# A change to a kernel

A Trainium2 kernel in raw Bass. Each change is traced through the code before it is run; then its result is given, and at the end why.

## The inputs

From the reference program:

~~~python
D_MODEL = 1024
BATCH = 1
SEQ = 512
DEPTH = 1
GRID_W = 64
CTX_LEN = 256
EPS = 1e-6
N_MOD = 6
HG_HEADS = 8
HG_DK = 128
HG_DV = 128
HG_WIDTH = HG_HEADS * HG_DK
HG_CHUNK = 32
CONV_WIDTH = D_MODEL
CONV_K = 3
N_HEADS = 16
N_KV_HEADS = 4
HEAD_DIM = 64
GQA_GROUP = N_HEADS // N_KV_HEADS
ATTN_WIDTH = N_HEADS * HEAD_DIM
KV_WIDTH = N_KV_HEADS * HEAD_DIM
Q_BLOCK = 128
ROPE_THETA = 10000.0
ATTN_SCALE = HEAD_DIM ** -0.5
N_BRANCHES = 3
IN_SPLITS = (HG_WIDTH,) * 5 + (CONV_WIDTH,) * 3 + (ATTN_WIDTH, KV_WIDTH, KV_WIDTH) + (D_MODEL,) * N_BRANCHES
IN_WIDTH = 5 * HG_WIDTH + 3 * CONV_WIDTH + ATTN_WIDTH + 2 * KV_WIDTH + N_BRANCHES * D_MODEL
N_EXPERTS = 16
EXPERT_FF = 1024
CAPACITY_FACTOR = 2
CHUNK = 64
MIX_WIDTH = D_MODEL
POOL_WIDTH = MIX_WIDTH // 2
POOL_WINDOWS = (2, 4, 8, 16)
POOL_GROUPS = len(POOL_WINDOWS)
POOL_GROUP_DIM = POOL_WIDTH // POOL_GROUPS
DN_WIDTH = MIX_WIDTH - POOL_WIDTH
DN_HEADS = 4
DN_HEAD_DIM = DN_WIDTH // DN_HEADS
CONV_K_2 = 4
def setup_inputs(seed=0):
    out = dict(first_inputs(seed))
    for name, value in second_inputs(seed + 1).items():
        if name != "x":
            out[name + "_2"] = value
    return out
def setup_inputs(seed=0):
    import zlib
    import numpy as np
    out = dict(_drawn_inputs(seed))
    spreads = {}
    factors = {'ctx': 6.029,
     'c_ctx': 2.868,
     'hg_norm_g': 4.095,
     'q_norm_g': 8.0,
     'k_norm_g': 8.0,
     'dt_bias_2': 64.0,
     'dn_out_norm_g_2': 4.206,
     'norm_xattn_g_2': 8.0,
     'mem_norm_g_2': 8.0,
     'a_log_2': 8.0,
     'norm_mlp_g_2': 6.505}
    for name, (base, spread) in spreads.items():
        noise = np.random.default_rng([zlib.crc32(name.encode()), seed]).standard_normal(out[name].shape)
        drawn = base * np.exp(spread * noise) if base else spread * noise
        out[name] = jnp.asarray(drawn.astype(out[name].dtype))
    for name, factor in factors.items():
        out[name] = (out[name] * factor).astype(out[name].dtype)
    return out
~~~

## The kernel

This version passes the check below. Parts that the changes do not touch are left out, as marked.

~~~python
from contextlib import ExitStack
import numpy as np
import concourse.bass as bass
from concourse import mybir
F32 = mybir.dt.float32
I32 = mybir.dt.int32
ALU = mybir.AluOpType
ACT = mybir.ActivationFunctionType
AX = mybir.AxisListType.X
P = 128
D = 1024
KC = D // P
S = 512
C = 256
T = C + S
LT, CT_ = S // P, C // P
# ... lines 17 to 21 left out
NE, CAP = 16, 64
# ... lines 23 to 71 left out
CONST_COLS, CONST, CONST_HEAD, CONST_SMALL = layout()
def view(ap, offset, dims):
    return bass.AP(ap.tensor, ap.offset + offset, [tuple(ap.ap[0])] + [tuple(d) for d in dims])
def bcast(ap, n):
    return ap.unsqueeze(len(ap.shape)).to_broadcast(list(ap.shape) + [n])
def bmid(ap, n):
    return view(ap, 0, [(0, n), tuple(ap.ap[-1])])
# ... lines 79 to 84 left out
    def take(self, *dims):
        n = int(np.prod(dims))
        assert self.at + n <= self.hi, (self.at, n, self.hi)
        ap = self.arena[:, self.at:self.at + n]
        self.at += n
        if len(dims) == 2:
            ap = ap.rearrange("p (a b) -> p a b", a=dims[0])
        if len(dims) == 3:
            ap = ap.rearrange("p (a b c) -> p a b c", a=dims[0], b=dims[1])
        return ap
class WeightStream:
# ... lines 96 to 121 left out
    def load(self, eng, name, then=None, between={}):
        ph = self.phases[name]
        n = len(ph["units"])
        for u, (src, dst, _, _) in enumerate(ph["units"]):
# ... lines 126 to 131 left out
        if ph["iters"] > 1:
            with eng.Fori(1, ph["iters"]) as i:
                for u, (src, dst, _, _) in enumerate(ph["units"]):
# ... lines 135 to 140 left out
        pe.wait_ge(self.full[s], i * (16 * per) + (ph["full"][s] + 16 * (ph["slots"][:u].count(s) + 1)))
    def dst(self, name, u):
        return self.phases[name]["units"][u][1]
def mixed_block_kernel(nc, A, out):
    ctx = ExitStack()
    with ctx:
        sems = {}
        def sem(name):
            if name not in sems:
# ... lines 150 to 158 stand in the diff
            return sem(once_at[name][0])
        def await_once(eng, name):
            group, n = once_at[name]
            eng.wait_ge(sem(group), n)
        COLS = 53000
        arena = ctx.enter_context(nc.sbuf_tensor("arena", [P, COLS], F32))
        psum = ctx.enter_context(nc.psum_tensor("psum", [P, 8, BANK], F32))
        fix = Carve(arena, 0, 5230)
# ... lines 167 to 170 left out
        ident, ones, ones_half, rot = (const(n) for n in ("ident", "ones", "ones_half", "rot"))
        cos, sin, eps, slots = (const(n) for n in ("cos", "sin", "eps", "slots"))
# ... lines 173 to 175 left out
        silu_c = fix.take(KC, 2)
        mod = fix.take(48, 2)
        scale1 = fix.take(KC, 2)
        scale2 = fix.take(KC)
# ... lines 180 to 183 left out
        mix_columns = fix.take(2, P)
        N1, N2G, HGN, FIN1, CONV1, ADAB, CVEC, QN, KN, DNN = 0, 8, 16, 24, 32, 56, 104, 120, 121, 122
        MIXN, XN, MEMN, MLPN, FIN2, PSC, CONV2 = 0, 8, 16, 24, 32, 40, 44
        SH_A, SC_A, G_A, SH_F, SC_F, G_F = range(6)
        lo = 5230
        XT = Carve(arena, lo, lo + 4096).take(KC, S)
        lo += 4096
        HT_LO = lo
# ... lines 192 to 202 left out
        RING_LO = COLS - 16384
        UNIT_LO = COLS - 8192
        EXTRA = (lo, RING_LO)
# ... lines 206 to 227 left out
        rows2 = stage.take(P)
# ... lines 229 to 231 left out
        c_exp = stage.take(2 * KC)
# ... lines 233 to 266 left out
        def sp_setup_late(sp):
            assert sp_rows(sp, rows2, ROWS2, sem("rows2_in")) == N_ROWS2
# ... lines 269 to 283 left out
        def pe_setup(pe):
            pe.wait_ge(sem("consts_in"), 16)
            pe.wait_ge(sem("rows1_in"), 16 * N_ROWS1)
            pe.transpose(psum[:, 7, 0:123], rows1[0:123, :], ident[0:123, 0:123]).then_inc(once("rows1_turned"), 1)
# ... lines 288 to 291 left out
            pe.transpose(psum[:, 7, 128:128 + 92], rows2[0:92, :], ident[0:92, 0:92]).then_inc(once("rows_turned"), 1)
# ... lines 293 to 298 left out
        def dve_turn_tile(dve, t):
            at_ = (t * P + C) % T
            dve.wait_ge(sem("turned"), t + 1)
            dve.tensor_copy(HT[:, :, at_:at_ + P], turn_bank(t).rearrange("p (k n) -> p k n", k=KC)).then_inc(sem("turn_out"), 1)
        def dve_setup(dve):
            dve.memset(psum[:, 4:7, :], 0.0)
            dve.drain()
            await_once(dve, "rows1_turned")
# ... lines 307 to 310 left out
            await_once(dve, "c_exp")
# ... lines 312 to 315 left out
            dve.tensor_tensor(silu_c.rearrange("p k w -> p w k"), c_exp.rearrange("p (w k) -> p w k", w=2),
                              vec1[:, CVEC:CVEC + 16].rearrange("p (w k) -> p w k", w=2), ALU.mult)\
               .then_inc(once("silu_c"), 1)
            dve_turn_tile(dve, 1)
            await_once(dve, "rows_turned")
# ... lines 321 to 323 left out
        def act_unit_tile(act, t):
# ... lines 325 to 332 left out
            act.activation(x_unit[:, t, :], token_tile(t), ACT.Identity, scale=root).then_inc(sem("x_unit"), 1)
        def act_setup(act):
# ... lines 335 to 339 left out
            act.activation(c_exp, vec1[:, CVEC:CVEC + 16], ACT.Exp, scale=-1.0).then_inc(once("c_exp"), 1)
# ... lines 341 to 349 left out
        def pe_mod_first(pe, k):
            if k == 0:
                await_once(pe, "silu_c")
# ... lines 353 to 379 left out
        def dve_mod_add(dve, r):
            dve.wait_ge(sem("mod_turned"), r + 1)
            turned = psum[:, 7, :].rearrange("p (c j w) -> p c j w", c=4, j=4)
            bias = vec1[:, ADAB + 16 * r:ADAB + 16 * r + 16].rearrange("p (j c) -> p c j", j=4)
# ... lines 384 to 387 left out
        def dve_mod(dve):
# ... lines 389 to 407 left out
        NORMS = []
        def norm(src, dst, n, scale, shift, bank, work, ready, folded, squares=None, parts=1):
            NORMS.append(dict(src=src, dst=dst, n=n, scale=scale, shift=shift, bank=bank, work=work, ready=ready,
                              folded=folded, squares=dst if squares is None else squares, parts=parts))
            return len(NORMS) - 1
        def sums_until(m):
            return sum(z["parts"] for z in NORMS[:m])
        def folds(m):
            return sum(z["folded"] for j, z in enumerate(NORMS[:m]) if j != n_mix)
# ... lines 417 to 420 left out
        def act_square_chunk(act, m, k):
            z = NORMS[m]
            act.wait_ge(sem(z["ready"](k)[0]), z["ready"](k)[1])
            act.activation(z["squares"][:, k, :], z["src"][:, k, :], ACT.Square).then_inc(sem("squares"), 1)
        def act_root(act, m, bias=None):
            z = NORMS[m]
            r = z["work"][:, 0:z["n"]]
            act.wait_ge(sem("sums"), sums_until(m) + 1)
            act.activation(r, psum[:, z["bank"], 0:z["n"]], ACT.Ln, bias=eps if bias is None else bias, scale=1.0 / D)
            act.drain()
            act.activation(r, r, ACT.Exp, scale=-0.5).then_inc(sem("roots"), 1)
# ... lines 432 to 435 left out
        def dve_fold(dve, m, k):
            z = NORMS[m]
            dve.wait_ge(sem("squares"), KC * m + k + 1)
            dve.tensor_tensor(z["squares"][:, 0, :], z["squares"][:, 0, :], z["squares"][:, k, :], ALU.add)
            dve.drain()
            if k == KC - 2:
                dve.sem_inc(sem("folded"), 1)
        def pe_norm(pe, m):
            z = NORMS[m]
            chunks = (0, KC - 1) if z["folded"] else range(KC)
            if z["folded"]:
                pe.wait_ge(sem("folded"), folds(m) + 1)
            for k in chunks:
                pe.wait_ge(sem("squares"), KC * m + k + 1)
                mm = pe.matmul(psum[:, z["bank"], 0:z["n"]], ones, z["squares"][:, k, :], start=(k == 0), stop=(k == KC - 1))
            mm.then_inc(sem("sums"), 1)
        def dve_norm(dve, m):
            z = NORMS[m]
            r = z["work"][:, 0:z["n"]]
            dve.wait_ge(sem("roots"), sums_until(m) + 1)
            for k in range(KC):
                ins = dve.scalar_tensor_tensor(z["dst"][:, k, :], z["src"][:, k, :], z["scale"](k), r, ALU.mult, ALU.mult)
                if z["shift"] is None:
                    ins.then_inc(sem("normed"), 1)
# ... lines 460 to 463 left out
        def dve_shift(dve, z, k):
            dve.drain()
            dve.tensor_scalar(z["dst"][:, k, :], z["dst"][:, k, :], z["shift"](k), None, ALU.add).then_inc(sem("normed"), 1)
        def normed(eng, m, k):
            eng.wait_ge(sem("normed"), KC * m + k + 1)
        def dve_first(dve):
            for w, at_, end in ((0, C, T), (1, 0, C)):
                for k in range(KC):
                    dve.tensor_scalar(HT[:, k, at_:end], HT[:, k, at_:end], scale1[:, k, w:w + 1],
                                      mod[:, SH_A * KC + k, w:w + 1], ALU.mult, ALU.add).then_inc(sem("first_normed"), 1)
# ... lines 474 to 476 left out
            dve.sem_inc(once("ht_sums"), 1)
# ... lines 478 to 581 left out
        def act_hg_copy(act, i, g):
# ... lines 583 to 585 left out
            if is_first(i) and g == 0:
                act.activation(hq_o[:, 0:S], psum[:, 0, :], ACT.Copy)
                act.activation(hq_o[:, S:2 * S], psum[:, 1, :], ACT.Copy).then_inc(sem("hq_copied"), 1)
# ... lines 589 to 699 left out
        def act_turn_keys(act, i):
            act.wait_ge(sem("keys_turned"), i)
            for b in range(3):
                m = 4 if b < 2 else 2
                ins = act.activation(hw_kt[:, 4 * b:4 * b + m, :],
# ... lines 705 to 749 left out
        def pe_hg(pe):
# ... lines 751 to 813 left out
        def dve_hg(dve):
# ... lines 815 to 943 left out
        def dve_item_done(dve, n):
# ... lines 945 to 967 left out
            if what != "query":
                at_ = C if what == "lat" else 0
# ... lines 970 to 981 left out
        def act_swap(act, n):
            c, what = ITEMS[n]
            m, at_ = item_cols(n), C if what == "lat" else 0
            act.wait_ge(sem("swapped"), n + 1)
            for half in range(2):
                rows = slice(64 * half, 64 * half + 64)
                ins = act.activation(a_k[2 * c + 1 - half][rows, at_:at_ + m], psum[rows, item_bank(n), 0:m], ACT.Copy)
            ins.then_inc(sem("swap_out"), 1)
# ... lines 990 to 1009 left out
        def pe_tail(pe):
# ... lines 1011 to 1057 left out
        def dve_tail(dve):
# ... lines 1059 to 1107 left out
        def turned_copy(eng, s, half):
# ... lines 1109 to 1114 left out
            ins = eng.tensor_copy(dst, src) if half else eng.activation(dst, src, ACT.Copy)
            ins.then_inc(sem(f"turned_out_{half}"), 1)
# ... lines 1117 to 1128 left out
        def act_values(act, q):
            act.wait_ge(sem("weighted"), q + 1)
            act.activation(cT[:, q, :], psum[:, values_place(q), :], ACT.Copy).then_inc(sem("attended"), 1)
# ... lines 1132 to 1152 left out
        def pe_gate(pe, q, phase):
            u = unit_of_fill(q, 0)
            wa, wb = gate_weights(q)
            sums = gate_sums(q)
# ... lines 1157 to 1184 left out
        def act_gate_copy(act, q):
# ... lines 1186 to 1188 left out
            act.activation(gate_a, psum[:, 6, 0:HALF], ACT.Copy).then_inc(sem("gate_copied"), 1)
# ... lines 1190 to 1208 left out
        def act_gate(act, q):
# ... lines 1210 to 1215 left out
            act.activation(m, m, ACT.Exp, scale=-1.0).then_inc(sem("gate_out"), 2)
# ... lines 1217 to 1242 left out
        def pe_attn(pe):
# ... lines 1244 to 1276 left out
        def dve_attn(dve):
# ... lines 1278 to 1352 left out
        def pe_merge(pe):
            pe.wait_ge(sem("branch_out"), FILLED - 1)
            pe_values(pe, PAIRS_Q - 1)
            for n, (kind, c) in enumerate(MERGE):
# ... lines 1357 to 1365 left out
                if n == 2:
                    pe.wait_ge(sem("turn_out"), NT + KC)
                    await_once(pe, "ct_sums")
# ... lines 1369 to 1387 left out
        def act_merge(act):
            act_values(act, PAIRS_Q - 1)
            for n, (kind, c) in enumerate(MERGE):
# ... lines 1391 to 1394 left out
                act.activation(mg_a[n % 2], psum[:, 4 * (n % 2), 0:HALF], ACT.Copy).then_inc(sem("merge_copied"), 1)
                if kind == "g":
                    m = mg_gate[c % 2]
                    act.wait_ge(sem("merge_out"), n + 1)
                    if c >= 2:
                        act.wait_ge(sem("yt_sums"), c - 1)
                    act.activation(m, mg_o[n % 2], ACT.Exp, scale=-1.0)
                    act.drain()
                    act.activation(m, m, ACT.Ln, bias=ones[:, 0:1])
                    act.drain()
                    act.activation(m, m, ACT.Exp, scale=-1.0).then_inc(sem("gate_out"), 1)
                if kind == "o":
                    act_square_chunk(act, n_ffn, 2 * c)
# ... lines 1408 to 1414 stand in the diff
                dve.wait_ge(sem("attended"), 2 * q + 2)
                token_sums(dve, cT[:, 2 * q:2 * q + 2, :], ct_t[:, q])
            dve.sem_inc(once("ct_sums"), 1)
            for n, (kind, c) in enumerate(MERGE):
                o, pair = mg_o[n % 2], slice(2 * c, 2 * c + 2)
                dve.wait_ge(sem("merge_copied"), n + 1)
                if n >= 2 and MERGE[n - 2][0] == "g":
                    dve.wait_ge(sem("gate_out"), FILLED + MERGE[n - 2][1] + 1)
                recombine(dve, 4 * (n % 2), mg_a[n % 2], mg_u, o)
# ... lines 1424 to 1432 left out
                    dve.tensor_tensor(y, y, o.rearrange("p (e n) -> p e n", e=2), ALU.add)
                    dve.drain()
                    token_sums(dve, y, yt_t[:, c])
                    dve.sem_inc(sem("yt_sums"), 1)
                if kind == "o":
                    for e in range(2):
                        dve_stream(dve, 2 * c + e, o[:, e * S:e * S + S])
                    for k in ((), (1,), (2, 3))[c]:
# ... lines 1441 to 1446 stand in the diff
                for k in ((4, 5), (6,))[e]:
                    dve_fold(dve, n_ffn, k)
        def dve_stream(dve, k, branch):
            dve.scalar_tensor_tensor(XT[:, k, :], branch, g_a[:, k:k + 1], stream[:, k, :], ALU.mult, ALU.add)\
               .then_inc(sem("w_out_out"), 1)
        def sp_await_w_out(sp):
            sp.wait_ge(sem("w_out_out"), KC)
        QUADS = [(0, 0), (0, 1), (3, 1), (2, 0), (1, 0), (2, 1), (3, 0)]
        def pe_seven(pe, wa, wb, sums, x, t, base, first, last, ready=None):
            for q in range(KC // 2):
# ... lines 1457 to 1459 left out
                terms = [(wa[:, e, :], x[:, e, 0:HALF]), (wa[:, o, :], x[:, o, 0:HALF]), (wb[:, o, :], t[:, q, 3, :]),
                         (sums[0][:, q, :], t[:, q, 0, :]), (sums[1][:, q, :], t[:, q, 2, :]),
                         (sums[2][:, q, :], t[:, q, 1, :]), (sums[3][:, q, :], x[:, o, HALF:S])]
                for m, (w, v) in enumerate(terms):
                    b, c = QUADS[m]
                    mm = pe.matmul(psum[:, base + b, c * HALF:(c + 1) * HALF], w, v, start=(first and q == 0 and m in (0, 2, 3, 4)),
                                   stop=(last and q == KC // 2 - 1), skip_group_check=True)
            return mm
        def weight_sums(eng, wa, wb, sums, formed):
            a, b = (w.rearrange("p (k h) n -> p h k n", h=2) for w in (wa, wb))
            eng.tensor_tensor(sums[0], b[:, 0], b[:, 1], ALU.add)
            eng.tensor_tensor(sums[2], a[:, 0], b[:, 0], ALU.subtract)
            eng.drain()
            eng.tensor_tensor(sums[1], sums[0], a[:, 0], ALU.subtract)
# ... lines 1474 to 1487 left out
        def recombine(dve, base, a, u, o):
# ... lines 1489 to 1491 left out
            dve.tensor_tensor(u[:, HALF:HALF + S].rearrange("p (j n) -> p j n", j=2),
                              psum[:, base + 2, :].rearrange("p (j n) -> p j n", j=2), bmid(u[:, 0:HALF], 2), ALU.add)
# ... lines 1494 to 1497 left out
        def act_quad(act, g, base, a):
            if g >= 2:
                act.wait_ge(sem("quad_out"), g - 1)
            act.activation(a, psum[:, base, 0:HALF], ACT.Copy).then_inc(sem("quad_copied"), 1)
# ... lines 1502 to 1505 left out
        h2T = Carve(arena, HT_LO, HT_LO + 4096).take(KC, S)
        n_ffn = norm(XT, h2T, S, lambda k: scale2[:, k:k + 1], lambda k: mod[:, SH_F * KC + k, 0:1], 4,
                     Carve(arena, EXTRA[0], EXTRA[1]).take(S), lambda k: ("w_out_out", k + 1), True)
        h2tok = yT.rearrange("p k n -> p (k n)").rearrange("p (t d) -> p t d", t=LT)
        PAIRS = NE // 2
        pairwise = Carve(arena, EXTRA[0], EXTRA[0] + 4096)
        ex = Carve(arena, HT_LO, HT_LO + 6144)
        ys = [pairwise.take(D) for _ in range(2)]
        turned_hot = [pairwise.take(S) for _ in range(2)]
        hot = [pairwise.take(LT, P) for _ in range(2)]
        xs = [ex.take(KC, P) for _ in range(2)]
        whot = [ex.take(LT, P) for _ in range(2)]
        rt = Carve(arena, EXTRA[0] + 4096, RING_LO)
        router = rt.take(KC, NE)
# ... lines 1520 to 1571 stand in the diff
            dve.tensor_tensor(aff, aff, bcast(aff_st[:, :, 0], NE), ALU.subtract)
            dve.drain()
            dve.sem_inc(once("logits_shifted"), 1)
            await_once(dve, "aff_exp")
            dve.tensor_reduce(aff_st[:, :, 0], aff, AX, ALU.add)
            dve.drain()
            dve.reciprocal(aff_st[:, :, 1], aff_st[:, :, 0])
            dve.drain()
            dve.tensor_tensor(aff, aff, bcast(aff_st[:, :, 1], NE), ALU.mult)
            dve.drain()
            dve.sem_inc(once("affinity"), 1)
            await_once(dve, "aff_turned")
            work = [row_work[0:NE, :], row_b[0:NE, :]]
            dve.tensor_copy(work[0], psum[0:NE, 6, :])
            dve.drain()
            for r in range(CAP // 8):
                dve.max(top8[0:NE, r, :], work[r % 2])
                dve.drain()
                dve.match_replace(work[(r + 1) % 2], top8[0:NE, r, :], work[r % 2], -1.0)
                dve.drain()
            chosen = row_b[0:NE, :]
            dve.tensor_scalar(chosen, work[0], 0.0, None, ALU.is_lt)
            dve.drain()
            dve.tensor_tensor_scan(row_work[0:NE, :], chosen, chosen, 0.0, ALU.add, ALU.max)
            dve.drain()
            dve.tensor_tensor(row_work[0:NE, :], row_work[0:NE, :], chosen, ALU.mult)
            dve.drain()
            dve.tensor_scalar(row_a[0:NE, :], row_work[0:NE, :], 1.0, None, ALU.subtract).then_inc(once("slots_row"), 1)
            await_once(dve, "slots_turned")
# ... lines 1601 to 1603 left out
        def dve_hot(dve, i):
# ... lines 1605 to 1607 left out
            for t in range(LT):
                dve.tensor_tensor(hot[i % 2][:, t, :].rearrange("p (e c) -> p e c", e=2), bmid(slots, 2),
                                  bcast(slotT[:, t, 2 * i:2 * i + 2], CAP), ALU.is_equal)
            dve.drain()
            dve.sem_inc(sem("one_hot"), 1)
            for t in range(LT):
                dve.tensor_tensor(whot[i % 2][:, t, :].rearrange("p (e c) -> p e c", e=2),
                                  hot[i % 2][:, t, :].rearrange("p (e c) -> p e c", e=2),
                                  bcast(aff[:, t, 2 * i:2 * i + 2], CAP), ALU.mult)
            dve.drain()
            dve.sem_inc(sem("weighted_hot"), 1)
        def pe_gather(pe, i, half):
            if half == 0:
                pe.wait_ge(sem("one_hot"), i + 1)
            if i == 0:
                pe.wait_ge(sem("htok_out"), 8)
            if i >= 2:
                pe.wait_ge(sem("scatter_out"), KC * (i - 2) + 7 + half)
            for k in range(4):
                for t in range(LT):
                    mm = pe.matmul(psum[:, 6 + half, k * P:(k + 1) * P], h2tok[:, t, (4 * half + k) * P:(4 * half + k + 1) * P],
                                   hot[i % 2][:, t, :], start=(t == 0), stop=(t == LT - 1))
            mm.then_inc(sem("gathered"), 1)
# ... lines 1631 to 1638 stand in the diff
                pe.wait_ge(sem("gather_out"), 2 * (i + 1) + 1)
            else:
                pe.wait_ge(sem("scatter_out"), KC * (i - 1) + 7)
            for t in range(LT):
                mm = pe.transpose(psum[:, 6, t * P:(t + 1) * P], whot[i % 2][:, t, :], ident)
            mm.then_inc(sem("hot_turned"), 1)
        def act_hot_turn(act, i):
            act.wait_ge(sem("hot_turned"), i + 1)
            act.activation(turned_hot[i % 2], psum[:, 6, :], ACT.Copy).then_inc(sem("hot_out"), 1)
        def scatter_bank(i, n):
            return (6, 7, 0, 1, 2, 3, 6, 7)[n] if i == PAIRS - 1 else 6 + n % 2
        def pe_scatter(pe, i, n):
# ... lines 1651 to 1653 left out
            if n == 1 and i < PAIRS - 1:
                pe.wait_ge(sem("gather_out"), 2 * (i + 1) + 2)
# ... lines 1656 to 1688 left out
        def pe_experts(pe):
            pe_gather(pe, 0, 0)
            pe_gather(pe, 0, 1)
            for i in range(PAIRS):
                pe.wait_ge(sem("gather_out"), 2 * i + 2)
# ... lines 1694 to 1731 left out
        def act_experts(act):
            act_gather(act, 0)
            for i in range(PAIRS):
                done(act, "experts", 0, PAIR_UNITS * i + 7)
                act.activation(e_gate, banks(0), ACT.Silu).then_inc(sem("expert_silu"), 1)
                for half in range(2):
                    act.wait_ge(sem("hidden_turned"), 2 * i + half + 1)
                    act.activation(e_hidT[:, 4 * half:4 * half + 4, :], psum[:, half, :].rearrange("p (c t) -> p c t", c=4),
                                   ACT.Copy).then_inc(sem("hidden_out"), 1)
# ... lines 1741 to 1744 left out
                act.activation(ys[i % 2], banks(4), ACT.Copy).then_inc(sem("ys_out"), 1)
        def dve_experts(dve):
# ... lines 1747 to 1763 left out
        after = Carve(arena, HT_LO + 4096, HT_LO + 6144)
        mix_sum = after.take(S)
        FOLDED = KC - 2
        fin_root = X2[:, KC - 1, :]
        fin_weight = vec1[:, FIN1:FIN1 + KC]
        def dve_mix_weights(dve):
# ... lines 1770 to 1777 left out
            dve.sem_inc(once("mix_columns"), 1)
        def dve_mix_fold(dve, k):
            dve.wait_ge(sem("squares"), KC * n_mix + k + 1)
# ... lines 1781 to 1786 left out
            if k == FOLDED - 1:
                dve.sem_inc(once("mix_folded"), 1)
        def pe_mix_norm(pe):
            await_once(pe, "mix_columns")
            await_once(pe, "mix_folded")
            pe.matmul(psum[:, 4, :], ones, mix_sum, start=True, stop=False)
            for n in range(KC - FOLDED):
                k = FOLDED + n
                pe.wait_ge(sem("squares"), KC * n_mix + k + 1)
                mm = pe.matmul(psum[:, 4, :], mix_columns[:, n, :], X2[:, k, :], start=False, stop=(k == KC - 1))
            mm.then_inc(sem("sums"), 1)
# ... lines 1798 to 1801 left out
        def dve_fin_fold(dve):
# ... lines 1803 to 1805 left out
            dve.sem_inc(once("fin_folded"), 1)
        def pe_fin_sum(pe, bank):
            await_once(pe, "fin_folded")
            pe.matmul(psum[:, bank, :], ones, X2[:, 0, :], start=True, stop=True).then_inc(once("fin_sum"), 1)
        def act_fin_root(act, bank):
            await_once(act, "fin_sum")
            act.activation(fin_root, psum[:, bank, :], ACT.Ln, bias=eps, scale=1.0 / D)
            act.drain()
            act.activation(fin_root, fin_root, ACT.Exp, scale=-0.5).then_inc(once("fin_root"), 1)
        def dve_fin_scale(dve):
            await_once(dve, "fin_root")
# ... lines 1817 to 1820 left out
        n_mix = norm(XT, hm, S, lambda k: mix_gain[:, k:k + 1], None, 4, after.take(S),
# ... lines 1822 to 1843 left out
        def sp_small2(sp):
# ... lines 1845 to 1850 left out
            at_, n_ = CONST_COLS["counts"]
            sp.dma_start(counts.rearrange("p a b -> p (a b)"), A["const_table"][:, at_:at_ + n_]).then_inc(sem("pool_in"), 16)
        def product(pe, name, i, u, x, bank, n=S, m=None):
# ... lines 1854 to 1861 left out
        def pe_in2(pe):
# ... lines 1863 to 1867 left out
            mm.then_inc(once("rows2"), 1)
# ... lines 1869 to 1871 left out
            await_once(pe, "fin_root")
            pe_rows_spread(pe)
            await_once(pe, "spread_copied")
            await_once(pe, "columns_copied")
# ... lines 1876 to 1891 left out
        def pe_rows_spread(pe):
            await_once(pe, "row_sums")
# ... lines 1894 to 1896 left out
            mm.then_inc(once("spread"), 1)
# ... lines 1898 to 1901 left out
            mm.then_inc(once("columns"), 1)
        def pe_l2_sum(pe, m):
# ... lines 1904 to 1906 left out
            pe.matmul(psum[:, 6 + m % 2, :], ones, l2_sq[m % 2], start=True, stop=True).then_inc(sem("l2_sum"), 1)
# ... lines 1908 to 1912 left out
        def act_in2(act):
            act.wait_ge(sem("gates_in"), 48)
            await_once(act, "rows2")
# ... lines 1916 to 1918 left out
            act.activation(head_par[GATE, 0:1], head_par[GATE, 0:1], ACT.Exp).then_inc(once("dt_added"), 1)
# ... lines 1920 to 1924 left out
            act.activation(row_e[GATE, :], row_e[GATE, :], ACT.Ln, bias=ones[GATE, 0:1]).then_inc(once("row_ln"), 1)
            act_fin_root(act, 3)
            await_once(act, "spread")
            act.activation(d_gc.rearrange("p (h t) x -> p h (t x)", h=DNH), psum[:, 2:6, :], ACT.Copy).then_inc(once("spread_copied"), 1)
            await_once(act, "d_factors")
# ... lines 1930 to 1932 left out
            await_once(act, "differences")
            act.activation(flat(d_c), flat(d_c), ACT.Abs)
            act.drain()
            act.activation(flat(d_c), flat(d_c), ACT.Exp, scale=-1.0).then_inc(once("decays"), 1)
# ... lines 1937 to 1946 left out
        def act_qkv_copy(act, n):
# ... lines 1948 to 1950 left out
            act.activation(cv_x[n % 2], psum[:, 2 + n % 2, :], ACT.Copy).then_inc(sem("qkv_out"), 1)
# ... lines 1952 to 1956 left out
        def act_l2_root(act, m):
# ... lines 1958 to 1962 left out
            act.activation(l2_rt[m % 2], l2_rt[m % 2], ACT.Exp, scale=-0.5).then_inc(sem("l2_root"), 1)
        def dve_in2(dve):
# ... lines 1965 to 1967 left out
            await_once(dve, "dt_added")
            t, e, g = row_t[GATE, :], row_e[GATE, :], row_g[GATE, :]
            await_once(dve, "row_ln")
# ... lines 1971 to 1976 left out
            dve.sem_inc(once("row_sums"), 1)
            dve_pool(dve, 0)
            dve_fin_scale(dve)
            await_once(dve, "columns")
            for m in range(2):
                ins = dve.tensor_copy(d_cols[:, m].rearrange("p h t -> p t h"),
                                      psum[:, 7 - m, 0:HTN].rearrange("p (t h) -> p t h", t=LT))
            ins.then_inc(once("columns_copied"), 1)
            await_once(dve, "spread_copied")
# ... lines 1986 to 1989 left out
            dve.sem_inc(once("d_factors"), 1)
            dve.tensor_tensor(d_c, d_gc, bcast(gcol, P), ALU.subtract)
            dve.drain()
            dve.sem_inc(once("differences"), 1)
            for gi in range(1, 4):
                dve_pool(dve, gi)
            for n in range(8):
# ... lines 1997 to 1999 left out
                if n == 1:
                    await_once(dve, "decays")
# ... lines 2002 to 2113 left out
            mm.then_inc(sem("both"), 1)
# ... lines 2115 to 2127 left out
        def pe_new_values(pe, t):
            for h in range(DNH):
                m = h * LT + t
                mm = pe.matmul(psum[:, 4 + t % 2, h * P:(h + 1) * P], d_u[:, m, :], d_vb[:, m, :], start=(h == 0), stop=(t == 0),
                               skip_group_check=True)
            return mm
        def pe_dn(pe):
# ... lines 2135 to 2240 left out
                dve.wait_ge(sem("both"), DNH * (l - 1) + h + 1)
# ... lines 2242 to 2259 left out
        def dve_dn(dve):
# ... lines 2261 to 2276 left out
            dve.sem_inc(once("queries_out"), 1)
# ... lines 2278 to 2286 left out
            dve.sem_inc(once("q_decayed"), 1)
# ... lines 2288 to 2320 left out
        def dve_wout2(dve):
# ... lines 2322 to 2334 left out
        def pe_wout2(pe):
# ... lines 2336 to 2338 left out
            for u in range(4):
# ... lines 2340 to 2342 left out
                if u == 1:
                    for h in range(DNH):
                        pe.wait_ge(sem("dn_out"), LT)
                        pe.matmul(psum[:, 4 + h, :], ones, flat(head(d_c, h)), start=True, stop=True).then_inc(sem("dn_mean"), 1)
# ... lines 2347 to 2385 left out
        def pe_mem(pe):
            pe.wait_ge(sem("small_in"), 32)
# ... lines 2388 to 2397 left out
        def pe_xproj(pe):
# ... lines 2399 to 2419 left out
        def act_xproj(act):
            n = 0
            for name, dst in (("xk", lambda u: x_k[:, u, :]), ("xv", lambda u: x_v[:, :, u * P:(u + 1) * P])):
                for u in range(8):
# ... lines 2424 to 2427 left out
                    act.activation(dst(u), src, ACT.Copy).then_inc(sem("xproj_out"), 1)
# ... lines 2429 to 2433 left out
        def dve_norm_x(dve):
            z = NORMS[n_x]
            r = z["work"][:, 0:S]
            dve.wait_ge(sem("roots"), sums_until(n_x) + 1)
            for k in range(KC):
                dve.scalar_tensor_tensor(hx[:, k, :], X2[:, k, :], z["scale"](k), r, ALU.mult, ALU.mult)
# ... lines 2440 to 2443 left out
            dve.sem_inc(sem("normed"), KC)
        def dve_xq(dve):
# ... lines 2446 to 2450 left out
        def pe_xattn(pe):
# ... lines 2452 to 2484 left out
        def act_xattn(act):
            for s in range(18):
# ... lines 2487 to 2492 left out
                if s >= 2:
# ... lines 2494 to 2498 left out
                    act.activation(x_pt[j % 2][:, :, t * P:(t + 1) * P], psum[:, 4 + r % 2, 0:C].rearrange("p (m n) -> p m n", m=CT_),
                                   ACT.Copy).then_inc(sem("turned_out_0"), 1)
# ... lines 2501 to 2503 left out
        def act_xvalues(act, j):
            for c in range(2):
                act.wait_ge(sem("weighted"), PAIRS_Q + 2 * j + c + 1)
                act.activation(xoT[:, 2 * j + c, :], psum[:, 6 + c, :], ACT.Copy).then_inc(sem("attended"), 1)
        def dve_xattn(dve):
# ... lines 2509 to 2528 left out
        def pe_xo(pe):
            for j in XO_JOBS:
                pe_job(pe, j, 4)
        def act_xo(act):
            act.preload_act_table_set("natural_log_exp_and_others")
            for g, j in enumerate(XO_JOBS):
                act_job(act, j)
                act.wait_ge(sem("xo_out"), g + 1)
                for k in (2 * g, 2 * g + 1):
                    act.activation(hx[:, k, :], X2[:, k, :], ACT.Identity, scale=vec2[:, MLPN + k:MLPN + k + 1])\
                       .then_inc(sem("normed"), 1)
                for k in (2 * g, 2 * g + 1):
                    act_square_chunk(act, n_mlp, k)
        def dve_xo(dve):
# ... lines 2543 to 2556 left out
        def pe_mlp_sums(pe, part, base):
            z = NORMS[n_mlp]
            if part == 0:
                pe.wait_ge(sem("folded"), folds(n_mlp) + 1)
                pe.wait_ge(sem("squares"), KC * n_mlp + KC)
# ... lines 2562 to 2564 left out
            mm.then_inc(sem("sums"), 1)
        def act_mlp_root(act, part, base):
            r = work2[:, HALF * part:HALF * part + HALF]
            act.wait_ge(sem("sums"), sums_until(n_mlp) + part + 1)
            act.activation(r, psum[:, base + 1, HALF:S], ACT.Ln, bias=eps, scale=1.0 / D)
            act.drain()
            act.activation(r, r, ACT.Exp, scale=-1.0).then_inc(sem("roots"), 1)
# ... lines 2572 to 2574 left out
        for half in range(2):
            for name, srcs in ((f"up_{half}", [w_up2[16 * half + u] for u in range(16)]),
                               (f"down_{half}", [w_dn2[half, g, b, c] for g in range(4) for b in range(2) for c in range(2)])):
                at_ = [u % 8 for u in range(16)]
# ... lines 2579 to 2595 left out
        for half in range(2):
# ... lines 2597 to 2640 left out
        def pe_mlp(pe):
            for j in range(UP_0, len(JOBS)):
                name, g, b, u = JOBS[j]
                if j in (UP_0 + 3, UP_0 + 4):
                    pe.wait_ge(sem("roots"), sums_until(n_mlp) + j - UP_0 - 2)
# ... lines 2646 to 2662 left out
        def dve_mlp(dve):
            for j in range(UP_0, len(JOBS)):
# ... lines 2665 to 2672 left out
                elif b == 1:
# ... lines 2674 to 2676 left out
                    if j == UP_0 + 9:
                        dve.wait_ge(sem("roots"), sums_until(n_mlp) + 2)
                    dve.tensor_tensor(oo, oo, bmid(work2, 2), ALU.mult)
                    dve.drain()
                    ins = dve.tensor_tensor(xx, xx, oo, ALU.add)
                    if name == "down_1":
                        ins.then_inc(sem("down_out"), 1)
# ... lines 2684 to 2689 left out
        n_last = norm(X2, hx, S, lambda k: vec2[:, FIN2 + k:FIN2 + k + 1], None, 2, work2,
                      lambda k: ("down_out", k // 2 + 1), True)
        out_tok = Carve(arena, CT_LO, CT_LO + 4096).take(LT, D)
        def pe_last(pe):
            for n in range(8):
                if n < 2:
                    normed(pe, n_last, 4 * n + 3)
                if n >= 4:
                    pe.wait_ge(sem(f"last_out_{n % 2}"), (n - 2) // 2)
                for c in range(4):
                    mm = pe.transpose(psum[:, n % 4, c * P:(c + 1) * P], hx[:, 4 * (n % 2) + c, (n // 2) * P:(n // 2 + 1) * P], ident)
                mm.then_inc(sem("last_turned"), 1)
        def last_copy(eng, n):
            eng.wait_ge(sem("last_turned"), n + 1)
            dst, src = out_tok[:, n // 2, (n % 2) * 512:(n % 2) * 512 + 512], psum[:, n % 4, :]
            ins = eng.activation(dst, src, ACT.Copy) if n % 2 else eng.tensor_copy(dst, src)
            ins.then_inc(sem(f"last_out_{n % 2}"), 1)
# ... lines 2707 to 2709 left out
        def dve_last(dve):
            for n in range(0, 8, 2):
                last_copy(dve, n)
        def sp_last(sp):
            for t in range(LT):
                for half in range(2):
                    sp.wait_ge(sem(f"last_out_{half}"), t + 1)
                sp.dma_start(out[0].rearrange("(t p) d -> t p d", p=P)[t], out_tok[:, t, :]).then_inc(sem("stored"), 16)
# ... lines 2718 to 2729 stand in the diff
        block = ctx.enter_context(nc.Block())
        @block.sync
        def _(sp):
            for step in SP_STEPS:
                step(sp)
        @block.tensor
        def _(pe):
            for step in PE_STEPS:
                step(pe)
        @block.vector
        def _(dve):
            for step in DVE_STEPS:
# ... lines 2742 to 2770 left out
~~~

## The check

Each version is built for the chip and then run in the instruction-level simulator with its race detector on. The run must end, and the outputs must be finite and agree with the reference within bounds. A version can fail by a data race, a semaphore race, a deadlock, NaN or inf, wrong values, a read of memory that it has not written, or a refusal by the build. The simulator fills memory that was never written with NaN and refuses most reads of bytes that still belong to an earlier tile.

## Change 1, to the kernel above

~~~diff
--- before.py
+++ after.py
@@ -150,9 +150,9 @@
                 sems[name] = ctx.enter_context(nc.semaphore(name))
             return sems[name]
         ONCE = {
-            "pe_once": ['rows1_turned', 'rows_turned', 'aff_turned', 'slots_turned', 'rows2', 'fin_sum', 'spread', 'columns'],
-            "act_once": ['c_exp', 'logits_out', 'aff_exp', 'dt_added', 'row_ln', 'fin_root', 'spread_copied', 'decays', 'row_exp'],
-            "dve_once": ['silu_c', 'ht_sums', 'ct_sums', 'logits_shifted', 'affinity', 'slots_row', 'mix_columns', 'mix_folded', 'fin_folded', 'row_sums', 'columns_copied', 'd_factors', 'differences', 'queries_out', 'q_decayed'],
+            "pe_once": ['rows1_turned', 'rows_turned', 'router_bias', 'aff_turned', 'slots_turned', 'rows2', 'fin_sum', 'spread', 'columns'],
+            "act_once": ['c_exp', 'aff_exp', 'dt_added', 'row_ln', 'fin_root', 'spread_copied', 'decays', 'row_exp'],
+            "dve_once": ['silu_c', 'ht_sums', 'ct_sums', 'router_scaled', 'logits_out', 'logits_shifted', 'affinity', 'slots_row', 'mix_columns', 'mix_folded', 'fin_folded', 'row_sums', 'columns_copied', 'd_factors', 'differences', 'queries_out', 'q_decayed'],
         }
         once_at = {name: (group, n + 1) for group, names in ONCE.items() for n, name in enumerate(names)}
         def once(name):
@@ -1408,7 +1408,7 @@
                     act_square_chunk(act, n_ffn, 2 * c + 1)
             act_square_chunk(act, n_ffn, KC - 2)
             act_square_chunk(act, n_ffn, KC - 1)
-            act_root(act, n_ffn)
+            act_token_root(act)
         def dve_merge(dve):
             dve_branch(dve, PAIRS_Q - 1, 1)
             for q in range(KC // 2):
@@ -1441,6 +1441,7 @@
                         dve_fold(dve, n_ffn, k)
                 if n == MERGE.index(("o", 1)):
                     dve.memset(psum[:, 5, :], 0.0)
+                    dve_router_weights(dve)
             for e in range(2):
                 done(dve, "w_out", 0, KC - 2 + e)
                 dve_stream(dve, KC - 2 + e, psum[:, 4 + 2 * e, :])
@@ -1520,52 +1521,99 @@
         aff = rt.take(LT, NE)
         aff_st = rt.take(LT, 2)
         slotT = rt.take(LT, NE)
+        router_s = rt.take(KC, NE)
+        router_b = rt.take(KC, NE)
+        bias = rt.take(NE)
+        r_col = rt.take(LT)
         rr = Carve(arena, HT_LO + 4096, HT_LO + 6144)
         aff_row, row_work, row_a, row_b = (rr.take(S) for _ in range(4))
         top8 = rt.take(8, 8)
         def sp_router(sp):
             sp.dma_start(router, A["router_w"][0].rearrange("(k p) e -> p k e", p=P)).then_inc(sem("small_in"), 16)
+        HTOK_ORDER = [0, 2, 1, 3, 4, 5, 6, 7]
+        def dve_router_weights(dve):
+            dve.wait_ge(sem("small_in"), 16)
+            dve.tensor_tensor(router_s, router, bcast(scale2, NE), ALU.mult)
+            dve.tensor_tensor(router_b, router, bcast(mod[:, SH_F * KC:SH_F * KC + KC, 0], NE), ALU.mult)
+            dve.drain()
+            dve.sem_inc(once("router_scaled"), 1)
+        def pe_logits(pe, k):
+            pe.wait_ge(sem("w_out_out"), k + 1)
+            j = 32 * (k % 4)
+            return pe.matmul(psum[j:j + NE, 5, :], router_s[:, k, :], XT[:, k, :], start=(k < 4), stop=(k >= 4))
+        def pe_token_sums(pe):
+            z = NORMS[n_ffn]
+            pe.wait_ge(sem("folded"), folds(n_ffn) + 1)
+            for k in (0, KC - 1):
+                pe.wait_ge(sem("squares"), KC * n_ffn + k + 1)
+                for t in range(LT):
+                    mm = pe.matmul(psum[:, 4, t:t + 1], z["squares"][:, k, t * P:(t + 1) * P], ones[:, 0:1],
+                                   start=(k == 0 and t == 0), stop=(k == KC - 1), skip_group_check=True)
+            mm.then_inc(sem("sums"), 1)
+        def pe_turn_tokens(pe, n):
+            pe.wait_ge(sem("w_out_out"), 6 if n % 2 == 0 else KC)
+            if n >= 4:
+                pe.wait_ge(sem("htok_out"), n - 3)
+            for c in range(4):
+                mm = pe.transpose(psum[:, n % 4, c * P:(c + 1) * P],
+                                  XT[:, 4 * (n % 2) + c, (n // 2) * P:(n // 2 + 1) * P], ident)
+            mm.then_inc(sem("htok"), 1)
         def pe_router(pe):
-            pe.wait_ge(sem("small_in"), 16)
-            for k in range(KC):
-                normed(pe, n_ffn, k)
-                j = 32 * (k % 4)
-                mm = pe.matmul(psum[j:j + NE, 5, :], router[:, k, :], h2T[:, k, :], start=(k < 4), stop=(k >= 4))
+            await_once(pe, "router_scaled")
+            pe.matmul(psum[:, 7, 0:P], ones, router_b.rearrange("p k e -> p (k e)"), start=True, stop=True)\
+              .then_inc(once("router_bias"), 1)
+            for k in range(KC - 2):
+                pe_logits(pe, k)
+            for n in HTOK_ORDER[0:2]:
+                pe_turn_tokens(pe, n)
+            pe_logits(pe, KC - 2)
+            pe_logits(pe, KC - 1).then_inc(sem("logits"), 1)
+            pe_token_sums(pe)
+            await_once(pe, "logits_out")
+            for t in range(LT):
+                mm = pe.transpose(psum[:, 7, t * P:(t + 1) * P], row_a[:, t * P:(t + 1) * P], ident)
             mm.then_inc(sem("logits"), 1)
-            for n in range(8):
-                if n == 4:
-                    await_once(pe, "logits_out")
-                    for t in range(LT):
-                        mm = pe.transpose(psum[:, 7, t * P:(t + 1) * P], row_a[:, t * P:(t + 1) * P], ident)
-                    mm.then_inc(sem("logits"), 1)
-                if n >= 4:
-                    pe.wait_ge(sem("htok_out"), n - 3)
-                for c in range(4):
-                    mm = pe.transpose(psum[:, n % 4, c * P:(c + 1) * P],
-                                      h2T[:, 4 * (n % 2) + c, (n // 2) * P:(n // 2 + 1) * P], ident)
-                mm.then_inc(sem("htok"), 1)
+            for n in HTOK_ORDER[2:4]:
+                pe_turn_tokens(pe, n)
             await_once(pe, "affinity")
             for t in range(LT):
                 mm = pe.transpose(psum[0:NE, 6, t * P:(t + 1) * P], aff[:, t, :], ident)
             mm.then_inc(once("aff_turned"), 1)
+            for n in HTOK_ORDER[4:]:
+                pe_turn_tokens(pe, n)
             await_once(pe, "slots_row")
             for t in range(LT):
                 mm = pe.transpose(psum[:, 7, t * NE:(t + 1) * NE], row_a[0:NE, t * P:(t + 1) * P], ident[0:NE, 0:NE])
             mm.then_inc(once("slots_turned"), 1)
+        def act_token_root(act):
+            act.wait_ge(sem("sums"), sums_until(n_ffn) + 1)
+            act.activation(r_col, psum[:, 4, 0:LT], ACT.Ln, bias=eps, scale=1.0 / D)
+            act.drain()
+            act.activation(r_col, r_col, ACT.Exp, scale=-0.5).then_inc(sem("roots"), 1)
         def act_router(act):
-            act.wait_ge(sem("logits"), 1)
-            act.activation(row_a, psum[:, 5, :], ACT.Copy).then_inc(once("logits_out"), 1)
-            for n in range(8):
-                act.wait_ge(sem("htok"), n + 1)
-                act.activation(h2tok[:, n // 2, (n % 2) * 512:(n % 2) * 512 + 512], psum[:, n % 4, :], ACT.Copy)\
-                   .then_inc(sem("htok_out"), 1)
-                if n == 4:
-                    await_once(act, "logits_shifted")
-                    act.activation(aff, aff, ACT.Exp).then_inc(once("aff_exp"), 1)
+            await_once(act, "logits_shifted")
+            act.activation(aff, aff, ACT.Exp).then_inc(once("aff_exp"), 1)
+            for at_, n in enumerate(HTOK_ORDER):
+                act.wait_ge(sem("htok"), at_ + 1)
+                act.activation(h2tok[:, n // 2, (n % 2) * 512:(n % 2) * 512 + 512], psum[:, n % 4, :], ACT.Identity,
+                               scale=r_col[:, n // 2:n // 2 + 1]).then_inc(sem("htok_out"), 1)
         def dve_router(dve):
+            dve.sem_inc(sem("normed"), KC)
+            await_once(dve, "router_bias")
+            dve.tensor_reduce(bias, psum[:, 7, 0:P].rearrange("p (k e) -> p e k", e=NE), AX, ALU.add)
+            dve.drain()
+            dve.wait_ge(sem("logits"), 1)
+            dve.tensor_copy(row_a, psum[:, 5, :])
+            dve.drain()
+            dve.sem_inc(once("logits_out"), 1)
             dve.wait_ge(sem("logits"), 2)
             parts = psum[:, 7, :].rearrange("p (t j e) -> p t e j", t=LT, j=4)
             dve.tensor_reduce(aff, parts[:, :, 0:NE, :], AX, ALU.add)
+            dve.drain()
+            dve.wait_ge(sem("roots"), sums_until(n_ffn) + 1)
+            dve.tensor_tensor(aff, aff, bcast(r_col, NE), ALU.mult)
+            dve.drain()
+            dve.tensor_tensor(aff, aff, bmid(bias, LT), ALU.add)
             dve.drain()
             dve.tensor_reduce(aff_st[:, :, 0], aff, AX, ALU.max)
             dve.drain()
@@ -1631,8 +1679,10 @@
         def act_gather(act, i):
             for half in range(2):
                 act.wait_ge(sem("gathered"), 2 * i + half + 1)
-                act.activation(xs[i % 2][:, 4 * half:4 * half + 4, :], psum[:, 6 + half, :].rearrange("p (k n) -> p k n", k=4),
-                               ACT.Copy).then_inc(sem("gather_out"), 1)
+                for k in range(4 * half, 4 * half + 4):
+                    ins = act.activation(xs[i % 2][:, k, :], psum[:, 6 + half, (k % 4) * P:(k % 4 + 1) * P], ACT.Identity,
+                                         scale=scale2[:, k:k + 1], bias=mod[:, SH_F * KC + k, 0:1])
+                ins.then_inc(sem("gather_out"), 1)
         def pe_hot_turn(pe, i):
             pe.wait_ge(sem("weighted_hot"), i + 1)
             if i < PAIRS - 1:
@@ -2718,12 +2768,12 @@
             sp.wait_ge(sem("stored"), 16 * LT)
         def N(f, m):
             return lambda e: f(e, m)
-        PE_STEPS = [pe_setup, pe_hg, pe_tail, pe_attn, pe_merge, N(pe_norm, n_ffn), pe_router, pe_experts, pe_mix_norm, pe_in2, pe_dn, pe_wout2, pe_xproj, pe_xattn, pe_xo, pe_mlp, N(pe_norm, n_last), pe_last]
-        DVE_STEPS = [dve_setup, dve_mod, dve_first, dve_hg, dve_tail, dve_attn, dve_merge, N(dve_norm, n_ffn), dve_router, dve_experts, N(dve_norm, n_mix), dve_in2, dve_dn, dve_wout2, dve_norm_x, dve_xq, dve_xattn, dve_xo, dve_mlp, N(dve_norm, n_last), dve_last]
+        PE_STEPS = [pe_setup, pe_hg, pe_tail, pe_attn, pe_merge, pe_router, pe_experts, pe_mix_norm, pe_in2, pe_dn, pe_wout2, pe_xproj, pe_xattn, pe_xo, pe_mlp, N(pe_norm, n_last), pe_last]
+        DVE_STEPS = [dve_setup, dve_mod, dve_first, dve_hg, dve_tail, dve_attn, dve_merge, dve_router, dve_experts, N(dve_norm, n_mix), dve_in2, dve_dn, dve_wout2, dve_norm_x, dve_xq, dve_xattn, dve_xo, dve_mlp, N(dve_norm, n_last), dve_last]
         ACT_STEPS = [act_setup, act_hg, act_tail, act_attn, act_merge, act_router, act_experts, act_mix_norm, act_in2, act_dn, N(act_norm, n_mem), N(act_squares, n_x), act_xproj, act_xattn, act_xo, act_mlp, act_last_root, act_last]
         BETWEEN = {"mod": {1: sp_setup_late}, "merge": {3: sp_x_again}, "experts": {SLOTS.index(0) - 1: sp_await_w_out}}
         SP_STEPS = [sp_setup] + [lambda e, n=n: ws.load(e, n, sp_mod_late if n == "hg" else None, BETWEEN.get(n, {})) for n in ws.phases]
-        SP_STEPS.insert(6, sp_router)
+        SP_STEPS.insert(5, sp_router)
         SP_STEPS.insert(1 + 1 + 1 + list(ws.phases).index('pool2'), sp_small2)
         SP_STEPS.append(sp_last)
         POOL_STEPS = [pool_hg, pool_merge]
~~~

### Trace

1. The hunks, in order.
   - ONCE: `router_bias` joins the PE group; `logits_out` moves from ACT to DVE; `router_scaled` joins DVE.
   - act_merge: `act_root(act, n_ffn)` becomes `act_token_root`.
   - dve_merge: `dve_router_weights` follows the memset of bank 5.
   - Router block: new tiles router_s, router_b, bias, r_col; HTOK_ORDER; logits from raw XT with scaled weights (bank 5); bias in bank 7; token sums in bank 4; token transposes of XT through banks 0-3 in a new order; ACT copies scaled by r_col; DVE applies r_col and bias to `aff`.
   - act_gather: four Identity activations per half with scale2 and shift, banks 6 and 7.
   - Step lists: the pe_norm and dve_norm entries for n_ffn go; sp_router moves from index 6 to 5.

2. ONCE counts. PE increments rows1_turned, rows_turned, router_bias, aff_turned, slots_turned in code order: 1 to 5, as listed. ACT has c_exp 1, aff_exp 2, and only act_router increments between them and dt_added. DVE has ct_sums early in dve_merge (3), router_scaled later in dve_merge (4), then logits_out 5, logits_shifted 6, affinity 7, slots_row 8. List and program order agree on all three engines.

3. router_scaled and its reads. `dve.wait_ge(sem("small_in"), 16)` covers the router DMA, whose 16 is the full count. scale2 is [P, 8] and `mod[:, SH_F * KC:..., 0]` is [P, 8]; bcast makes both [P, 8, 16], matching router. After the two products a drain precedes the increment. The lines that fill scale2, and the SP phases around index 5, are left out. Whether an earlier tenant of the rt columns is still live when the DMA lands cannot be settled from the printed lines.

4. Bank 7 for the bias. Is it free when PE writes `psum[:, 7, 0:P]`? dve_router_weights runs after the recombine of ("o", 1), whose group is the one that frees bank 5 for the memset, hence base 4 and banks 4-7. The last w_out chunks are read from `4 + 2 * e`, banks 4 and 6. PE awaits router_scaled, so bank 7 and the memset of bank 5 both precede it. The product sums router_b over partitions for 128 (k, e) columns; DVE reduces over k to 16. DVE drains, then increments logits_out after the bank 5 copy, and PE overwrites bank 7 only after `await_once(pe, "logits_out")`. Closed by that line.

5. Logits. k=0 writes partitions 0-15 with start, k=3 partitions 96-111 with start, k=4 partitions 0-15 again without start, k=7 likewise. Each start clears only its own quadrant of the bank, as the Trainium skill's PSUM page gives it. XT chunk k is guarded by `w_out_out >= k + 1`. The memset gives the unwritten partitions zeros before the whole-bank copy into row_a.

6. Token sums. Bank 4 was last read by the stream of chunk 6. `squares >= KC * n_ffn + 8` needs ACT to have squared chunk 7, which waits w_out_out 8, so that read is over. One start, at k=0, t=0, clears the bank's bits for all quadrants; columns 1-3 then overwrite, and k=7 adds to all four. `mm.then_inc(sem("sums"), 1)` gives one count, matching parts=1. act_token_root reads [P, 4] and leaves r_col; the DVE multiply waits on roots. ACT uses r_col only after logits_shifted, which follows that wait. Ordered.

7. Router algebra. aff gets r times the sum of router*scale2*x, plus the bias through bmid(bias, 4), which is shift times router summed. The gather selects r*x rows and act_gather applies scale2 and shift per feature partition. The forms agree with a norm followed by scale and shift.

8. Other waits of removed blocks. dve_norm's KC increments of normed are replaced by `dve.sem_inc(sem("normed"), KC)`, and roots and sums still gain one each. No cycle appears: PE reaches positions 2 and 3 without htok_out, then waits for affinity, which needs aff_exp, issued by ACT before its first copy.

9. The transpose ring. HTOK_ORDER is [0, 2, 1, 3, 4, 5, 6, 7]; the bank is n % 4. By position the banks are 0, 2, 1, 3, 0, 1, 2, 3. The first two wait w_out_out 6: chunks 0-3 of XT are written and the ("o", 2) recombine that used banks 0-3 is over. n=1 and n=3 wait for 8.
   ACT reads in the same position order: `act.wait_ge(sem("htok"), at_ + 1)`, then the copy, then htok_out + 1. So htok_out reaches 1 after n=0 (bank 0), 2 after n=2 (bank 2), 3 after n=1 (bank 1), 4 after n=3 (bank 3).

10. Does `pe.wait_ge(sem("htok_out"), n - 3)` still match that order? By hand:
   - n=4, bank 0, waits 1; needs n=0's copy, count 1. Holds.
   - n=5, bank 1, waits 2; needs n=1's copy, count 3. Short by one.
   - n=6, bank 2, waits 3; needs n=2's copy, count 2. Holds with one spare.
   - n=7, bank 3, waits 4; needs count 4. Holds.
   With the old order n=1 was second, so 2 was right for n=5; the constant was not changed with the order.

11. Does something else order PE's n=5 writes after ACT's read of bank 1 for n=1? Between them PE passes affinity and n=4's wait. Affinity needs aff_exp, which ACT increments before any of the copies, so it says nothing of them. n=4 asks htok_out 1. n=5 asks 2, which ACT gives on finishing n=2, just before it starts the bank 1 copy. PE's later waits, slots_row among them, come after n=5 in its queue. Nothing orders the two.

12. Can they meet in time? After aff_exp DVE has a few short ops on 64 columns before affinity, while ACT has 512-column copies to make. PE is then likely waiting at htok_out 2 and is released as ACT opens the bank 1 copy. The transposes write psum[:, 1, 0:512], the same bytes and quadrants. The PSUM page states that a TensorE write with a ScalarE read in one bank and quadrant is a collision, not an arbitrated access.

13. Remaining places. xs in the HT area overwrites squares chunk 0, which token_sums read; that write follows gathered, later on PE, and matmuls complete in order. h2tok overlies yT, and its first write follows logits_shifted, hence all of w_out. In act_gather the last of four activations increments; ScalarE's queue is strict FIFO, and both operands are SBUF [P, 1]. Growth of 276 columns in rt is small.

14. The one fault established is in step 10: n=5's transposes into bank 1 are not ordered after ACT's copy of n=1. The missing order does not depend on the schedule, and the timing makes an actual overlap likely. Forecast: the race detector reports a data race on PSUM bank 1, PE write against ACT read.

Verdict before the run: it fails with a data race (chance of passing: 4 in 100).

### Result

The version failed with a data race.

~~~text
PsumBankConflict: PSUM bank conflict (core 0): PE WRITE(psum) and the earlier Activation READ(psum) both use PSUM bank 1, partitions 0-31, and nothing orders them: the earlier instruction is Activation instruction #394 and engine PE is only synchronized with Activation instructions through #393.
Prior Instruction I-12733 : ACT Activation wait:S[htok]>=3 out=[dt.float32@arena_set+28270:[[53000, 128], [1, 512]]] in=[dt.float32@psum_set+512:[[4096, 128], [1, 512]], 0, dt.float32@arena_set+36486:[[53000, 128], [1, 1]], 0] func=ActivationFunctionType.Identity  update:S[htok_out]++1
Current Instruction I-3759 :  PE Matmult wait:S[htok_out]>=2 out=[dt.float32@psum_set+512:[[4096, 128], [1, 128]]] in=[dt.float32@arena_set:[[53000, 128], [1, 128]], dt.float32@arena_set+7534:[[53000, 128], [1, 128]]] start_tensor_calc=True stop_tensor_calc=True is_transpose=True tile_size=(128, 128) tile_position=(0, 0) 
~~~

## Trying a fix

Step 10 found it: the Activation read waiting `htok` 3 is n=1's copy from bank 1 (`psum_set+512`), and PE's Matmult waiting `htok_out` 2 is n=5's first transpose. The wait must be the bank's previous position plus one: 1, 3, 2, 4.

~~~diff
--- before.py
+++ after.py
@@ -1554,5 +1554,5 @@
             pe.wait_ge(sem("w_out_out"), 6 if n % 2 == 0 else KC)
             if n >= 4:
-                pe.wait_ge(sem("htok_out"), n - 3)
+                pe.wait_ge(sem("htok_out"), HTOK_ORDER.index(n - 4) + 1)
             for c in range(4):
                 mm = pe.transpose(psum[:, n % 4, c * P:(c + 1) * P],
~~~

The wait for n=5 becomes 3, which `act_router` supplies only when the copy of n=1 has finished; n=4, 6 and 7 wait 1, 2 and 4. No cycle arises: the first four transposes precede every such wait on PE. No space or increment changes. The remaining risk is a fault hidden behind this stop, in the gather with its scale and shift or in columns whose earlier use stands in left-out lines. Chance of passing: 86 in 100.

The patched version passed the check.

The pass confirms that the new wait orders block 5's transposes after the copy of block 1; the patched version was not run on a chip. The patch cures the fault and keeps the new order. Only block 5's threshold had to change: block 6's old threshold of 3 was safe too, and its new 2 adds nothing after the wait for 3 at block 5. No other printed wait needs the same correction.

## Why change 1 failed

The rule, from the PSUM page of the Trainium skill: a TensorE write and a ScalarE read of one bank and quadrant at the same time collide, and the reader can get wrong data. Before the change, blocks were copied in index order, so copy number n - 3 was always that of block n - 4, the last user of the bank. On a chip the copy could read wrong data whenever the two overlap; this was not run there.

The trace in hindsight. The forecast was right. Steps 9 to 11 decided it, and the message confirms the bank, the wait and the engines.

Step 6 names a later wait than the one that first protects bank 4. The k=0 matmuls write the bank before PE reaches the wait for `squares` at `KC * n_ffn + 8`. The stream of chunk 6 makes `w_out_out` 7, which PE has already awaited in `pe_logits(pe, KC - 2)`, so the conclusion holds.

Step 12's timing is an estimate that the message does not measure; the message names a missing order. Step 3 left open, on lines not printed, whether the router DMA's columns are free when it lands. The patched version changes only the wait and passes, which settles that for the simulator. Step 4 inferred base 4 for the ("o", 1) group and step 9 took banks 0-3 for the ("o", 2) group, and the MERGE list that would show both is not printed.

To carry over. When a list reorders the trips of a loop over reused buffers, PSUM banks or others, and the consumer counts its copies in list order, check each wait against the position in the list, counted from 0, of the trip that last used the buffer. Unless something else orders the reuse, the threshold must be at least that position plus one, since a threshold written in the loop index counts the old order.
